# A change to a kernel

A Trainium2 kernel in Tile. Each change is traced through the code before it is run; then its result is given, and at the end why.

## The inputs

From the reference program:

~~~python
D_MODEL = 1024
BATCH = 1
SEQ = 2048
DEPTH = 1
CHUNK = 64
Q_BLOCK = 128
N_MEM = 256
EPS = 1e-6
FOX_HEADS = 8
FOX_HEAD_DIM = 64
FOX_WIDTH = FOX_HEADS * FOX_HEAD_DIM
GDN_HEADS = 4
GDN_HEAD_DIM = 128
GDN_WIDTH = GDN_HEADS * GDN_HEAD_DIM
CONV_K = 4
MEM_HEADS = 4
MEM_HEAD_DIM = 128
MEM_WIDTH = MEM_HEADS * MEM_HEAD_DIM
N_BRANCH = 3
BRANCH_WIDTH = 512
IN_SIZES = (FOX_WIDTH, FOX_WIDTH, FOX_WIDTH, FOX_HEADS, FOX_WIDTH,
            GDN_WIDTH, GDN_WIDTH, GDN_WIDTH, GDN_HEADS, GDN_HEADS, GDN_WIDTH,
            MEM_WIDTH, MEM_WIDTH,
            N_BRANCH * D_MODEL)
N_IN = sum(IN_SIZES)
kernel_name = 'hybrid_fox_gdn_memory_gated_merge'
_drawn_inputs = setup_inputs
def setup_inputs(seed: int = 0) -> dict:
    key = jax.random.key(seed)
    ks = jax.random.split(key, 16)
    f32 = jnp.float32
    x = jax.random.normal(ks[0], (BATCH, SEQ, D_MODEL), f32)
    mem = jax.random.normal(ks[1], (BATCH, N_MEM, D_MODEL), f32)
    norm_g = 1.0 + 0.02 * jax.random.normal(ks[2], (DEPTH, D_MODEL), f32)
    w_in = jax.random.normal(ks[3], (DEPTH, D_MODEL, N_IN), f32) * (D_MODEL ** -0.5)
    b_fg = 1.0 + 3.0 * jax.random.uniform(ks[4], (DEPTH, FOX_HEADS), f32)
    b_merge = 0.02 * jax.random.normal(ks[5], (DEPTH, N_BRANCH * D_MODEL), f32)
    conv_w = jax.random.normal(ks[6], (DEPTH, CONV_K, 3 * GDN_WIDTH), f32) * (CONV_K ** -0.5)
    a_log = jnp.log(jax.random.uniform(ks[7], (DEPTH, GDN_HEADS), f32, 1.0, 16.0))
    dt0 = jnp.exp(jax.random.uniform(ks[8], (DEPTH, GDN_HEADS), f32,
                                     float(np.log(1e-3)), float(np.log(1e-1))))
    dt_bias = dt0 + jnp.log(-jnp.expm1(-dt0))
    gdn_norm_g = 1.0 + 0.02 * jax.random.normal(ks[9], (DEPTH, GDN_HEAD_DIM), f32)
    mem_norm_g = 1.0 + 0.02 * jax.random.normal(ks[10], (DEPTH, D_MODEL), f32)
    w_mem_kv = jax.random.normal(ks[11], (DEPTH, D_MODEL, 2 * MEM_WIDTH), f32) * (D_MODEL ** -0.5)
    w_branch = jax.random.normal(ks[12], (DEPTH, N_BRANCH, BRANCH_WIDTH, D_MODEL), f32) * (BRANCH_WIDTH ** -0.5)
    w_out = jax.random.normal(ks[13], (DEPTH, D_MODEL, D_MODEL), f32) * (0.5 * D_MODEL ** -0.5)
    final_norm_g = 1.0 + 0.02 * jax.random.normal(ks[14], (D_MODEL,), f32)
    return {'x': x, 'mem': mem, 'norm_g': norm_g, 'w_in': w_in, 'b_fg': b_fg,
            'b_merge': b_merge, 'conv_w': conv_w, 'a_log': a_log, 'dt_bias': dt_bias,
            'gdn_norm_g': gdn_norm_g, 'mem_norm_g': mem_norm_g, 'w_mem_kv': w_mem_kv,
            'w_branch': w_branch, 'w_out': w_out, 'final_norm_g': final_norm_g}
def setup_inputs(seed=0):
    import zlib
    import numpy as np
    out = dict(_drawn_inputs(seed))
    spreads = {}
    factors = {'mem': 3.612,
     'norm_g': 8.0,
     'b_merge': 21.69,
     'gdn_norm_g': 64.0,
     'mem_norm_g': 8.0,
     'w_mem_kv': 3.419,
     'final_norm_g': 8.257}
    for name, (base, spread) in spreads.items():
        noise = np.random.default_rng([zlib.crc32(name.encode()), seed]).standard_normal(out[name].shape)
        drawn = base * np.exp(spread * noise) if base else spread * noise
        out[name] = __import__('jax').numpy.asarray(drawn.astype(out[name].dtype))
    for name, factor in factors.items():
        out[name] = (out[name] * factor).astype(out[name].dtype)
    return out
~~~

## The kernel

This version passes the check below. Parts that the changes do not touch are left out, as marked.

~~~python
import collections
import heapq
import itertools
from contextlib import ExitStack
import concourse.bass as bass
import concourse.tile as tile
from concourse import mybir
from concourse.masks import make_identity
from concourse._compat import with_exitstack
F32 = mybir.dt.float32
F32R = mybir.dt.float32r
BF16 = mybir.dt.bfloat16
AF = mybir.ActivationFunctionType
ALU = mybir.AluOpType
AX = mybir.AxisListType
PSUM = bass.MemoryType.PSUM
DRAM = bass.MemoryType.DRAM
P = 128
EPS = 1e-6
INF = float("inf")
class Plan:
    LAT = 0.35
    RATE = 320.0
    def __init__(self):
        self.t = {"act": 0.0, "dve": 0.0, "pool": 0.0}
        self.pe = 0.0
        self.sp = 0.0
        self.bus = 0.0
        self.parts = []
        self.events = []
        self.n = 0
    def at(self, t, fn):
        self.n += 1
        heapq.heappush(self.events, (t, self.n, fn))
    def op(self, eng, dur, after=0.0):
        start = max(self.t[eng], after)
        self.t[eng] = start + dur
        return start + dur + self.LAT
    def act(self, n, after=0.0):
        return self.op("act", 0.17 + 0.00085 * n, after)
    def dve(self, n, after=0.0):
        return self.op("dve", 0.15 + 0.00105 * n, after)
    def pool(self, n, after=0.0):
        return self.op("pool", 0.19 + 0.0022 * n, after)
    def dma(self, kb=0.0, after=0.0):
        start = max(self.pe, self.sp, after)
        self.sp = start + 0.45
        self.bus = max(self.bus, start) + kb / self.RATE
        return max(start + 3.0, self.bus + 2.5)
    def add(self, gen, first=False):
        part = [gen, None]
        try:
            part[1] = next(gen)
        except StopIteration:
            return
        self.parts.insert(0 if first else len(self.parts), part)
    def run(self, last):
        last = [last, next(last)]
        def when(part):
            w = part[1][0]
            return w() if callable(w) else w
        while self.parts or last or self.events:
            while self.events and self.events[0][0] <= self.pe:
                heapq.heappop(self.events)[2]()
            order = self.parts + ([last] if last else [])
            for part in order:
                if when(part) <= self.pe:
                    break
            else:
                self.pe = min([when(part) for part in order] + [e[0] for e in self.events[:1]], default=self.pe)
                if self.pe == INF:
                    raise RuntimeError("the parts wait for each other")
                continue
            self.pe += part[1][1]
            try:
                part[1] = part[0].send(self.pe + self.LAT)
            except StopIteration:
                if part is last:
                    last = None
                else:
                    self.parts.remove(part)
class Feed:
    def __init__(self, pl, n):
        self.pl, self.left, self.asked = pl, n, collections.deque()
    def ask(self, load, use):
        self.asked.append((load, use))
        self.pump()
    def pump(self):
        while self.asked and self.left:
            load, use = self.asked.popleft()
            self.left -= 1
            tile, t = load()
            self.pl.at(t, lambda: self.landed(use, tile))
    def landed(self, use, tile):
        use(tile)
        self.left += 1
        self.pump()
class Stores:
    def __init__(self, pl):
        self.pl, self.q = pl, collections.deque()
    def ask(self, t, fn, tile=True):
        self.q.append((fn, tile))
        self.pl.at(t, lambda: self.go(fn))
    def go(self, fn):
        while any(f is fn for f, _ in self.q):
            self.q.popleft()[0]()
    def leave(self, n):
        while sum(tile for _, tile in self.q) > n:
            self.q.popleft()[0]()
class Ring:
    def __init__(self, pool, tag, n):
        self.pool, self.tag, self.free, self.i = pool, tag, [0.0] * n, 0
    def when(self):
        return self.free[self.i % len(self.free)]
    def take(self, name):
        k = self.i % len(self.free)
        self.i += 1
        self.free[k] = INF
        t = self.pool.tile([P, 512], F32, tag=self.tag, name=name, bufs=len(self.free))
        return t, k
    def done(self, k, t):
        self.free[k] = t
class Banks:
    class User:
        def __init__(self, banks, limit):
            self.banks, self.limit, self.mine = banks, limit, {}
        def when(self):
            t = sorted(self.mine.values())
            return max(min(self.banks.free), t[-self.limit] if len(t) >= self.limit else 0.0)
        def take(self, name):
            b = self.banks
            k = b.free.index(min(b.free))
            for u in b.users:
                u.mine.pop(k, None)
            b.free[k] = self.mine[k] = INF
            return b.pool.tile([P, 512], F32, tag=f"{b.tag}{k}", name=name, bufs=1), k
        def done(self, k, t):
            self.banks.free[k] = self.mine[k] = t
    def __init__(self, pool, tag, n):
        self.pool, self.tag, self.free, self.users = pool, tag, [0.0] * n, []
    def user(self, limit):
        self.users.append(Banks.User(self, limit))
        return self.users[-1]
def later(*ws):
    return lambda: max(w() if callable(w) else w for w in ws)
def four(ps):
    return ps.rearrange("p (a b) -> p a b", a=4)
@with_exitstack
def tile_trunk(ctx, tc, x, mem, norm_g, w_in, w_v, w_lg, b_fg, b_mg, conv_w, a_log, dt_b,
               gdn_g, mem_g, w_kv, w_br, w_out, final_g, out):
    nc = tc.nc
    S, D = x.shape
    NM = mem.shape[0]
    KT = D // P
    NG = S // 512
    NCH = S // P
    CPS = min(8, NCH)
    NSET = NCH // CPS
    pl = Plan()
    const = ctx.enter_context(tc.tile_pool(name="const", bufs=1))
    dram = ctx.enter_context(tc.tile_pool(name="dram", bufs=1, space=DRAM))
    psd = ctx.enter_context(tc.tile_pool(name="psd", bufs=2, space=PSUM))
    rd = Ring(psd, "d", 2)
    def bc(ap, n):
        return ap.unsqueeze(2).to_broadcast([ap.shape[0], ap.shape[1], n])
    ident = const.tile([P, P], F32, name="ident")
    make_identity(nc, ident)
    m32 = const.tile([P, P], F32, name="m32")
# ... lines 169 to 171 left out
    gn_col = const.tile([P, 1], F32, name="gn_col")
    bmg = const.tile([P, 24], F32, name="bmg")
    cw = const.tile([P, 12, 4], F32, name="cw")
    def move(dst, src, kb=0.0, after=0.0):
        nc.sync.dma_start(dst, src)
        return pl.dma(kb, after)
    def load_consts():
        move(gn_col, gdn_g)
        move(bmg, b_mg)
        nc.vector.tensor_scalar(bmg, bmg, 0.5, None, ALU.mult)
        move(cw, conv_w)
    Gt = const.tile([P, NCH, 4], F32, name="Gt")
    Bt = const.tile([P, NCH, 4], F32, name="Bt")
    WQ = const.tile([P, NCH, 4], F32, name="WQ")
    EGL = const.tile([P, NCH, 4], F32, name="EGL")
    dqh = [dram.tile([P, 4, 512], F32, name=f"dqh{g}") for g in range(NG)]
    dql = [dram.tile([P, 4, 512], F32, name=f"dql{g}") for g in range(NG)]
    dkh = [dram.tile([P, 4, 512], F32, name=f"dkh{g}") for g in range(NG)]
    dkl = [dram.tile([P, 4, 512], F32, name=f"dkl{g}") for g in range(NG)]
    dv = [dram.tile([P, 8, 4, P], F32, name=f"dv{g}") for g in range(NG)]
    dza = [dram.tile([P, 4, 512], F32, name=f"dza{g}") for g in range(NG)]
    dzb = [dram.tile([P, 4, 512], F32, name=f"dzb{g}") for g in range(NG)]
    dzm = [dram.tile([P, 4, 512], F32, name=f"dzm{g}") for g in range(NG)]
    dgq = [dram.tile([P, 4, 12, P], F32, name=f"dgq{g}") for g in range(NG)]
    dgt = [dram.tile([P, 24, 512], F32, name=f"dgt{g}") for g in range(NG)]
    dya = [dram.tile([P, 4, 512], F32, name=f"dya{g}") for g in range(NG)]
    dyb = [dram.tile([P, 4, 2, 512], F32, name=f"dyb{g}") for g in range(NG)]
    dym = [dram.tile([P, 4, 2, 512], F32, name=f"dym{g}") for g in range(NG)]
    dpt = [[dram.tile([P, 8, 512], F32, name=f"dpt{n}_{g}") for g in range(NG)] for n in range(2)]
    dF = dram.tile([2, 8, S], F32, name="dF")
    dG = [dram.tile([4, 512], F32, name=f"dG{g}") for g in range(NG)]
    dkq = [dram.tile([P, 8, P], F32, name=f"dkq{c}") for c in range(NCH)]
    dau = [dram.tile([P, 4, 2, P], F32, name=f"dau{c}") for c in range(NCH)]
    dkv = [dram.tile([P, 8, P], F32, name=f"dkv{c}") for c in range(NCH)]
    dblk = [dram.tile([CPS * 16, 1024], F32, name=f"dblk{s}") for s in range(NSET)]
    dinv = [dram.tile([CPS * 16, 2, 1024], F32, name=f"dinv{s}") for s in range(NSET)]
    dL = [dram.tile([2, 512], F32, name=f"dL{n}") for n in range(8 * NG)]
    dR = [dram.tile([512], F32, name=f"dR{n}") for n in range(8 * NG)]
    AHEAD = 0.4
    def rsqrt(pool, dst, src, n, tag, after):
        yield after - AHEAD, 0.0
        s = pool.tile([P, n], F32, tag=tag + "s", name=tag + "s")
        nc.scalar.activation(s, src, AF.Sqrt)
        after = pl.op("act", 1.6, after)
        yield after - AHEAD, 0.0
        r = pool.tile([P, n], F32, tag=tag + "r", name=tag + "r")
        nc.vector.reciprocal(r, s)
        t = pool.tile([P, n], F32, tag=tag + "t", name=tag + "t")
        nc.vector.tensor_mul(t, r, r)
        nc.vector.tensor_mul(t, t, src)
        nc.vector.tensor_scalar(t, t, -0.5, 1.5, ALU.mult, ALU.add)
        nc.vector.tensor_mul(dst, r, t)
        return pl.op("dve", 0.9, after)
    HA = list(range((NG + 1) // 2))
    HB = list(range((NG + 1) // 2, NG))
    sA, sB, sW = ExitStack(), ExitStack(), ExitStack()
    wp = sW.enter_context(tc.tile_pool(name="wp", bufs=2, side="right"))
    hpB = sB.enter_context(tc.tile_pool(name="hpB", bufs=1, side="right"))
    hpA = sA.enter_context(tc.tile_pool(name="hpA", bufs=1, side="right"))
    hh = [(hpA if g in HA else hpB).tile([P, KT, 512], F32R, name=f"hh{g}") for g in range(NG)]
    hl = [(hpA if g in HA else hpB).tile([P, KT, 512], F32R, name=f"hl{g}") for g in range(NG)]
    ps1 = ExitStack()
    psw = ps1.enter_context(tc.tile_pool(name="psw", bufs=3, space=PSUM))
# ... lines 235 to 239 left out
    def load_x(pool, src, row, bufs):
        xt = pool.tile([P, D], F32, tag="xt", name="xt", bufs=bufs)
        return xt, move(xt, src[row: row + P, :], 512)
    def rms_transposed(pool, load, ntile, g_bc, hi, lo, col0, ring, batch, on_dve=(), parts=1):
        tend = 0.0
        for t0 in range(0, ntile, batch):
            ss = pool.tile([P, batch], F32, tag="ss", name="ss")
            xts = []
            t1 = 0.0
            for t in range(t0, t0 + batch):
                xt, td = load(t)
                acc = ss[:, t - t0:t - t0 + 1]
                if t in on_dve:
                    jk = pool.tile([P, D], F32, tag="jkv", name="jkv", bufs=1)
                    nc.vector.scalar_tensor_tensor(jk, xt, 1.0, xt, ALU.mult, ALU.mult, accum_out=acc)
                    t1 = pl.dve(D, td)
                else:
                    n = D // parts
                    sp = acc if parts == 1 else pool.tile([P, parts], F32, tag="sp", name="sp")
                    for q in range(parts):
                        jk = pool.tile([P, n], F32, tag="jk", name="jk", bufs=1)
# ... lines 261 to 263 left out
                    t1 = pl.act(D, td)
                xts.append(xt)
            nc.vector.tensor_scalar(ss, ss, 1.0 / D, EPS, ALU.mult, ALU.add)
            rs = pool.tile([P, batch], F32, tag="rs", name="rs")
# ... lines 268 to 286 left out
    def load_w(src, nm, eng_lo=None):
        kt = src.shape[1]
        cell = []
        def load():
            raw = wp.tile([P, kt, P], F32, tag="wraw", name=f"wr_{nm}")
            return raw, move(raw, src, kt * 64)
        def use(raw):
            hi = wp.tile([P, kt, P], F32R, tag="whi", name=f"wh_{nm}")
            nc.scalar.copy(hi, raw)
            lo = wp.tile([P, kt, P], F32R, tag="wlo", name=f"wl_{nm}")
            t = pl.act(kt * P, pl.pe)
            if eng_lo is None:
                nc.gpsimd.tensor_sub(lo, raw, hi.bitcast(F32))
                t = pl.pool(kt * P, t)
            else:
                eng_lo.tensor_sub(lo, raw, hi.bitcast(F32))
                t = pl.dve(kt * P, t)
            cell.extend((hi, lo, t))
        w_feed.ask(load, use)
        return cell
    def there(*cells):
        return lambda: max(c[2] if c else INF for c in cells)
    def mm3k(ps, wh, wl, xh, xl, k):
        kt = wh.shape[1]
        nc.tensor.matmul(ps, wh[:, k, :], xh[:, k, :], start=(k == 0), stop=False)
        nc.tensor.matmul(ps, wh[:, k, :], xl[:, k, :], start=False, stop=False)
        nc.tensor.matmul(ps, wl[:, k, :], xh[:, k, :], start=False, stop=(k == kt - 1))
    outs = Stores(pl)
    def ev_tile(nm):
        outs.leave(2)
        return wp.tile([P, 512], F32, tag="ev", name=nm, bufs=3)
    def ev_v(g, a, ps):
        full = hpA.tile([P, 544], F32, tag="xb", name="vf", bufs=2)
# ... lines 320 to 330 left out
    def ev_split(dh, dl, i):
        def f(g, ps):
            th = ev_tile("evh").bitcast(F32R)
            nc.scalar.copy(th, ps)
            e = pl.act(512, pl.pe)
            outs.ask(e, lambda: move(dh[g][:, i, :], th.bitcast(F32), 256))
            tl = ev_tile("evl").bitcast(F32R)
            nc.vector.tensor_sub(tl, ps, th.bitcast(F32))
            e = pl.dve(512, e)
            outs.ask(e, lambda: move(dl[g][:, i, :], tl.bitcast(F32), 256))
            return e
        return f
    def ev_silu2(dst, i):
        def f(g, ps):
            t = ev_tile("evt")
            nc.scalar.activation(t, ps, AF.Tanh, scale=0.5)
            nc.vector.scalar_tensor_tensor(t, t, 1.0, ps, ALU.add, ALU.mult)
            e = pl.dve(512, pl.act(512, pl.pe))
            outs.ask(e, lambda: move(dst[g][:, i, :], t, 256))
            return e
        return f
    def ev_gate(i):
        def f(g, ps):
            t = ev_tile("evg")
            nc.scalar.activation(t, ps, AF.Tanh, bias=bmg[:, i:i + 1], scale=0.5)
            e = pl.act(512, pl.pe)
            outs.ask(e, lambda: move(dgt[g][:, i, :], t, 256))
            return e
        return f
    def ev_conv(i, wi):
        prev = [None]
        def f(g, ps):
            xb = hpA.tile([P, 544], F32, tag="xb", name="xb", bufs=2)
# ... lines 364 to 378 left out
        return f
    def ev_silu(dst, i):
        def f(g, ps):
            t = ev_tile("evs")
            nc.scalar.activation(t, ps, AF.Silu)
            e = pl.act(512, pl.pe)
            outs.ask(e, lambda: move(dst[g][:, i, :], t, 256))
            return e
        return f
    def part_norm():
        with tc.tile_pool(name="p0", bufs=2) as p0:
            warm = p0.tile([P, 1], F32, name="warm", bufs=1)
            nc.vector.memset(warm, 1.0)
            nc.scalar.activation(warm, warm, AF.Sqrt)
            g_bc = p0.tile([P, D], F32, name="g_bc", bufs=1)
# ... lines 394 to 407 left out
    def part_logits():
        with tc.tile_pool(name="lg", bufs=1) as lg:
            wraw = lg.tile([P, KT, 16], F32, name="lgraw")
            move(wraw, w_lg, 64)
            wlh = lg.tile([P, KT, P], F32R, name="wlh")
# ... lines 413 to 417 left out
            bias = lg.tile([64, 1], F32, name="lgb")
            coef = lg.tile([64, 1], F32, name="lgc")
            sgn = lg.tile([64, 1], F32, name="lgs")
# ... lines 421 to 429 left out
            rmask = lg.tile([64, 512], F32, name="rmask")
            nc.vector.memset(rmask, 1.0)
            nc.vector.memset(rmask[:, ::P], 0.0)
            loc = lg.tile([64, S], F32, name="loc")
            t0 = pl.op("dve", 3.0, pl.dma()) + 3.0
            for g in range(NG):
# ... lines 436 to 444 left out
                z = lg.tile([64, 512], F32, tag="z", name="z", bufs=2)
# ... lines 446 to 448 left out
                sg = lg.tile([64, 512], F32, tag="sg", name="sg", bufs=2)
                nc.scalar.activation(sg, z, AF.Sigmoid)
                nc.vector.tensor_scalar(z, z, bias, sgn, ALU.add, ALU.mult)
                e = lg.tile([64, 512], F32, tag="e", name="e")
                nc.vector.scalar_tensor_tensor(e, z, -1.0, z, ALU.mult, ALU.min)
                nc.scalar.activation(e, e, AF.Exp)
                p1 = lg.tile([64, 512], F32, tag="p1", name="p1")
                nc.vector.tensor_scalar(p1, e, 1.0, None, ALU.add)
                l1 = lg.tile([64, 512], F32, tag="l1", name="l1")
# ... lines 458 to 477 left out
            tot = lg.tile([8, NCH + 1], F32, name="tot")
            nc.vector.memset(tot, 0.0)
            nc.vector.tensor_copy(tot[:, 1:NCH + 1], loc[0:8, P - 1::P])
            car = lg.tile([8, NCH + 1], F32, name="car")
            one = lg.tile([8, NCH + 1], F32, name="one")
            nc.vector.memset(one, 1.0)
            nc.vector.tensor_tensor_scan(car, one, tot, 0.0, ALU.mult, ALU.add)
            for g in range(NG):
                F = loc[0:8, g * 512:(g + 1) * 512]
# ... lines 487 to 489 left out
                Fh = lg.tile([8, 512], F32R, tag="Fh", name="Fh")
                nc.vector.tensor_copy(Fh, F)
                Fl = lg.tile([8, 512], F32R, tag="Fl", name="Fl")
# ... lines 493 to 497 left out
    NT = NM // P
    msc = float(P) ** -0.5
    mem_s = {"left": 4 * NG, "kv": 0, "q": 0, "pr": 0, "y": 0, "PT": 0, "nready": INF, "ready": INF}
    def split(hi, lo, src, n, after):
        nc.scalar.copy(hi, src)
        nc.vector.tensor_sub(lo, src, hi.bitcast(F32))
        return pl.dve(n, pl.act(n, after))
    def part_memory():
        mks = ExitStack()
        mkv = mks.enter_context(tc.tile_pool(name="mkv", bufs=1))
        for nm in ("mkh", "mkl"):
            mem_s[nm] = mkv.tile([P, 4, NM], F32R, name=nm)
        for nm in ("mvh", "mvl"):
            mem_s[nm] = mkv.tile([P, NT, 4, P], F32R, name=nm)
        with tc.tile_pool(name="mn", bufs=1) as mn:
            mnh = mn.tile([P, KT, NM], F32R, name="mnh")
            mnl = mn.tile([P, KT, NM], F32R, name="mnl")
            g_bc = mn.tile([P, D], F32, name="mg_bc")
# ... lines 516 to 521 left out
        with tc.tile_pool(name="mm", bufs=2) as mp:
# ... lines 523 to 525 left out
    def ev_kv(j):
        def f(g, ps):
            if j < 4:
                e = split(mem_s["mkh"][:, j, :], mem_s["mkl"][:, j, :], ps[:, 0:NM], NM, pl.pe)
                mem_s["kv"] += 1
                return e
            vt = mem_s["mn"].tile([P, NM], F32, tag="vt", name="vt")
            nc.scalar.copy(vt, ps[:, 0:NM])
            e = pl.act(NM, pl.pe)
            pl.add(part_vt(j, vt, e))
            return e
        return f
    def part_vt(j, vt, t2):
        yield later(t2, rc.when), 0.22
        pt, kb = rc.take("ptkv")
        for t in range(NT):
            nc.tensor.transpose(pt[:, t * P:(t + 1) * P], vt[:, t * P:(t + 1) * P], ident)
        rc.done(kb, split(mem_s["mvh"][:, :, j - 4, :], mem_s["mvl"][:, :, j - 4, :],
                          pt[:, 0:NM].rearrange("p (t n) -> p t n", t=NT), NM, pl.pe))
        mem_s["kv"] += 1
    def ev_mem(h):
        def f(g, ps):
            mp = mem_s["mp"]
            qh = mp.tile([P, 512], F32R, tag="mqh", name="mqh")
            ql = mp.tile([P, 512], F32R, tag="mql", name="mql")
            e = split(qh, ql, ps, 512, pl.pe)
            pl.add(part_mem_attn(mem_s["q"], g, h, qh, ql, e))
            mem_s["q"] += 1
            return e
        return f
    def part_mem_attn(n, g, h, qh, ql, tq):
        mp, mkh, mkl, mvh, mvl = (mem_s[n] for n in ("mp", "mkh", "mkl", "mvh", "mvl"))
        yield (lambda: 0.0 if mem_s["pr"] == n and mem_s["y"] >= n - 1 else INF), 0.0
        zm = mp.tile([P, 512], F32, tag="zm", name="zm")
        move(zm, dzm[g][:, h, :], 256)
        prs = []
        for t2 in range(2):
# ... lines 563 to 570 left out
            st = mp.tile([P, 4, 2], F32, tag="mst", name="mst")
# ... lines 572 to 574 left out
            pr = mp.tile([P, 2, NM], F32, tag="pr", name="pr")
# ... lines 576 to 584 left out
        for t2 in range(2):
            pr, t1 = prs[t2]
            yield later(t1, rc.when, lambda: 0.0 if mem_s["PT"] == n else INF), 0.44
            if t2 == 0:
                PTh = mp.tile([P, NT, 512], F32R, tag="PTh", name="PTh", bufs=1)
                PTl = mp.tile([P, NT, 512], F32R, tag="PTl", name="PTl", bufs=1)
# ... lines 591 to 600 left out
        po, kb = rc.take("pom")
# ... lines 602 to 610 left out
        yh = mp.tile([P, 512], F32, tag="yh", name="yh", bufs=1)
# ... lines 612 to 620 left out
    def part_gdn_a():
        with tc.tile_pool(name="ga", bufs=2) as ga:
            nxt = {}
            def load_chunk(c):
                g, cc = divmod(c, 4)
                kqv = ga.tile([P, 12, P], F32, tag="kqv", name="kqv")
                move(kqv, dgq[g][:, cc], 768)
                Gb = ga.tile([P, 4, P], F32, tag="Gb", name="Gb")
                nxt[c] = kqv, Gb, move(Gb, dG[g][:, cc * P:(cc + 1) * P].partition_broadcast(P), 256) + 1.0
            for c in range(NCH):
# ... lines 631 to 637 left out
                gam = ga.tile([P, 4, P], F32, tag="gam", name="gam")
# ... lines 639 to 641 left out
                sm = ga.tile([P, 8, 4], F32, tag="sm", name="sm")
                ssk, ssq, cs, rin, kds, nt, tp = (sm[:, i, :] for i in range(7))
                jk = ga.tile([P, P], F32, tag="gjk", name="gjk")
                KV = ga.tile([P, 8, P], F32, tag="KV", name="KV")
# ... lines 646 to 692 left out
                AU = ga.tile([P, 4, 2, P], F32, tag="AU", name="AU")
# ... lines 694 to 707 left out
                eG = ga.tile([P, 4, P], F32, tag="eG", name="eG")
# ... lines 709 to 721 left out
    def load_wv(pool):
        v_s["w"] = hi, lo = [pool.tile([P, KT, 512], F32R, name=n) for n in ("wvh", "wvl")]
        def piece(i):
            k = slice(2 * i, 2 * i + 2)
            def load():
                raw = wp.tile([P, 2, 512], F32, tag="wraw", name="wr_v")
                return raw, move(raw, w_v[:, k, :], 512)
            def use(raw):
                nc.scalar.copy(hi[:, k], raw)
                nc.gpsimd.tensor_sub(lo[:, k], raw, hi[:, k].bitcast(F32))
                t = pl.pool(1024, pl.act(1024, pl.pe))
                v_s["left"] -= 1
                if not v_s["left"]:
                    v_s["ready"] = t
            w_feed.ask(load, use)
        for i in range(KT // 2):
            piece(i)
    def values_if(ready, must):
        if v_s["done"] or not must and not ready():
            return
        for g in range(NG):
# ... lines 743 to 756 left out
    def part_gdn_inv():
        with tc.tile_pool(name="gi", bufs=1) as gi:
            load_wv(gi)
            NB = CPS * 16
            for s in range(NSET):
                E = gi.tile([NB, 32, 32], F32, tag="bk", name="bk")
# ... lines 763 to 766 left out
                tmp = gi.tile([NB, 32, 32], F32, tag="tmp", name="tmp")
                for i in range(1, 32):
                    yield t1 - AHEAD, 0.0
                    nc.vector.tensor_tensor(tmp[:, 0:i, 0:i], E[:, 0:i, 0:i],
                                            E[:, 0:i, i].unsqueeze(1).to_broadcast([NB, i, i]), ALU.mult)
                    nc.vector.tensor_reduce(E[:, 0:i, i], tmp[:, 0:i, 0:i], AX.X, ALU.add, negate=True)
                    t1 = pl.op("dve", 0.5 + 0.0033 * i * i, t1 - pl.LAT)
                yield t1 - AHEAD, 0.0
                nc.vector.tensor_copy(tmp, E.rearrange("p j i -> p i j"))
                t1 = pl.dve(1024, t1)
                yield t1 + 2.0, 0.0
                move(dinv[s][:, 0], E.rearrange("p j i -> p (j i)"), 512)
                t1 = move(dinv[s][:, 1], tmp.rearrange("p j i -> p (j i)"), 512)
            yield t1 + 1.0, 0.0
            yield (lambda: 0.0 if v_s["done"] else INF), 0.0
    def part_gdn_b():
        gbs = ExitStack()
        gb = gbs.enter_context(tc.tile_pool(name="gb", bufs=1))
        dd = gb.tile([P, 2, 4, P], F32, name="dd")
        nc.gpsimd.memset(dd, 0.0)
        St0 = gb.tile([P, 4, P], F32, tag="St", name="St0", bufs=2)
        nc.gpsimd.memset(St0, 0.0)
        inv = {}
        st = {"S": St0, "lev": 0, "chain": 0, "out": 0}
        def tmp(nm, tag, n):
            return gb.tile([P, 4, P], F32, tag=tag, name=nm, bufs=n)
        def levels():
            for c in range(NCH):
                s, c8 = divmod(c, CPS)
                yield (lambda: 0.0 if st["chain"] >= c - 1 else INF), 0.0
                U = tmp("U", "U", 2)
                move(U, dau[c][:, :, 0, :], 256)
# ... lines 799 to 804 left out
                yield t1, 0.0
                U32 = tmp("U32", "lv", 2)
                nc.gpsimd.tensor_tensor(U32, U, m32.unsqueeze(1).to_broadcast([P, 4, P]), ALU.mult)
                t1 = pl.pool(512, t1)
# ... lines 809 to 811 left out
                for h in range(4):
                    nc.tensor.matmul(pB[:, h], U32[:, h], dd[:, 1, h], start=True, stop=True)
                Bs = tmp("Bs", "lv", 2)
                nc.scalar.copy(Bs, pB)
                t1 = pl.act(512, pl.pe + pl.LAT)
# ... lines 817 to 822 left out
                E = tmp("E", "E", 2)
# ... lines 824 to 831 left out
                ET = gb.tile([64, 4, 64], F32, tag="ET", name="ET")
# ... lines 833 to 840 left out
                B2 = gb.tile([P, 4, 64], F32, tag="B2", name="B2")
# ... lines 842 to 853 left out
        def chain():
            yield pl.pe + 2.0, 0.0
            for c in range(NCH):
                g, cc = divmod(c, 4)
                yield (lambda: 0.0 if st["out"] >= c - 1 else INF), 0.0
                KQ = gb.tile([P, 8, P], F32, tag="KQ", name="KQ")
                move(KQ, dkq[c], 512)
                KV = gb.tile([P, 8, P], F32, tag="KV2", name="KV2")
                move(KV, dkv[c], 512)
                Aq = tmp("Aq", "Aq", 1)
                td = move(Aq, dau[c][:, :, 1, :], 256)
                zb = tmp("zb", "zb", 1)
                move(zb, dzb[g][:, :, cc * P:(cc + 1) * P], 256)
                St = st["S"]
                yield later(td, lambda: inv[c][1] - 1.5 if c in inv else INF, rc.when), 0.88
                E, te = inv[c]
# ... lines 870 to 873 left out
                X = tmp("X", "ch", 3)
                nc.vector.tensor_tensor(X, KV[:, 4:8], pZ, ALU.subtract)
                t1 = pl.dve(512, pl.pe + pl.LAT)
                rc.done(kb, t1)
                Se = tmp("Se", "ch", 3)
                nc.gpsimd.tensor_tensor(Se, St, bc(EGL[:, c, :], P), ALU.mult)
                ts = pl.pool(512, pl.pe)
# ... lines 881 to 885 left out
                Y = tmp("Y", "ch", 3)
# ... lines 887 to 892 left out
                for h in range(4):
                    nc.tensor.matmul(pS[:, h], KV[:, h], Y[:, h], start=True, stop=True)
                Sn = tmp("Sn", "St", 2)
                nc.vector.tensor_tensor(Sn, Se, pS, ALU.add)
                t2 = pl.dve(512, max(pl.pe + pl.LAT, ts))
                rc.done(kb, t2)
                yield later(t1, rg.when), 1.75
                pO, kb = rg.take("pO")
                pO = four(pO)
                for h in range(4):
                    nc.tensor.matmul(pO[:, h], KQ[:, 4 + h], St[:, h], start=True, stop=False)
                    nc.tensor.matmul(pO[:, h], Aq[:, h], Y[:, h], start=False, stop=True)
                st["S"] = Sn
                st["chain"] = c + 1
                pl.add(tail(c, pO, kb, zb))
        def tail(c, pO, kb, zb):
            g, cc = divmod(c, 4)
            so = gb.tile([P, 4], F32, tag="so", name="so")
            jk = gb.tile([P, P], F32, tag="jk2", name="jk2")
            for h in range(4):
                nc.scalar.activation(jk, pO[:, h], AF.Square, accum_out=so[:, h:h + 1])
            t1 = pl.op("act", 1.9, pl.pe + pl.LAT)
            yield t1 - AHEAD, 0.0
            nc.vector.scalar_tensor_tensor(so, so, 1.0 / P, WQ[:, c, :], ALU.mult, ALU.add)
            t1 = pl.op("dve", 0.3, t1)
            ro = gb.tile([P, 4], F32, tag="ro", name="ro")
            t1 = yield from rsqrt(gb, ro, so, 4, "gb", t1)
            ob = tmp("ob", "ob", 1)
            nc.vector.tensor_tensor(ob, pO, bc(ro, P), ALU.mult)
            t1 = pl.dve(512, t1)
            rg.done(kb, t1)
            yield later(t1, rc.when), 0.44
            pR, kb = rc.take("pR")
            pR = four(pR)
            for h in range(4):
                nc.tensor.transpose(pR[:, h], ob[:, h], ident)
            nc.vector.scalar_tensor_tensor(zb, pR, gn_col, zb, ALU.mult, ALU.mult)
            e = pl.dve(512, pl.pe + pl.LAT)
            rc.done(kb, e)
            yield e - AHEAD, 0.0
            hi, lo = ob.bitcast(F32R), zb.bitcast(F32R)
            nc.scalar.copy(hi, zb)
            e = pl.act(512, e)
            nc.gpsimd.tensor_sub(lo, zb, ob)
            e = pl.pool(512, e)
            yield e, 0.0
            for i, v in enumerate((ob, zb)):
                move(dyb[g][:, :, i, cc * P:(cc + 1) * P], v, 256, e)
            st["out"] = c + 1
        pl.add(chain())
        pl.add(levels())
        yield (lambda: 0.0 if st["out"] == NCH else INF), 0.0
        gbs.close()
    def part_fox():
# ... lines 947 to 949 left out
        psx = fs.enter_context(tc.tile_pool(name="psx", bufs=2, space=PSUM))
        ro, rq, banks = Ring(psx, "o", 1), Ring(psx, "q", 1), Banks(psx, "s", 4)
        rs, rp = banks.user(3), banks.user(3)
        LAG = 3
        fx = fs.enter_context(tc.tile_pool(name="fx", bufs=1))
        NK, NQ = 6, 4
        KA = [fx.tile([P, 512], F32R, name=f"KA{i}") for i in range(NK)]
        KB = [fx.tile([P, 512], F32R, name=f"KB{i}") for i in range(NK)]
        QA = [fx.tile([P, 512], F32R, name=f"QA{i}") for i in range(NQ)]
        QB = [fx.tile([P, 512], F32R, name=f"QB{i}") for i in range(NQ)]
        blk = fx.tile([P, 4, P], F32, name="blk")
        Vs = [fx.tile([P, 4, 192], F32R, name=f"Vs{i}") for i in range(NK)]
        ones = fx.tile([P, P], F32R, name="ones")
        mneg = fx.tile([P, 512], F32, name="mneg")
# ... lines 964 to 966 left out
        mnegT = fx.tile([P, P], F32, name="mnegT")
# ... lines 968 to 981 left out
        mts = [fx.tile([P, 100], F32R, name=f"mt{i}") for i in range(2)]
        for i in range(2):
            nc.vector.memset(mts[i].bitcast(F32), 0.0)
        kready, vready, qready, mready = {}, {}, {}, {}
        st = {"s": 0, "pv": 0, "L": 0, "gate": 0}
        NU = 8 * NG
        def kv(h, g):
            return (NG * h + g) % NK
        def free(h, g):
            i = NG * h + g - NK
            return 0 if i < 0 else NG * (i // NG + 1)
        def prep():
            for h in range(8):
                hp, hj = divmod(h, 2)
                r = slice(64 * hj, 64 * hj + 64)
                for g in range(NG):
                    yield (lambda: 0.0 if st["s"] >= free(h, g) else INF), 0.0
                    a, b = KA[kv(h, g)].bitcast(F32), KB[kv(h, g)].bitcast(F32)
                    move(a[64:66], dF[:, h, g * 512:(g + 1) * 512], 4)
                    move(a[0:64], dkh[g][r, hp, :], 128)
                    move(b[0:64], dkh[g][r, hp, :], 128)
                    kready[h, g] = move(b[64:128], dkl[g][r, hp, :], 128)
                    yield (lambda: 0.0 if st["pv"] >= free(h, g) else INF), 0.0
                    V = Vs[kv(h, g)]
                    vready[h, g] = move(V[:, :, 0:128].bitcast(F32), dv[g][:, h], 256)
                    yield vready[h, g], 0.0
        def load_q(n):
            h, G = divmod(n, NG)
            hp, hj = divmod(h, 2)
            r = slice(64 * hj, 64 * hj + 64)
            a, b = QA[n % NQ].bitcast(F32), QB[n % NQ].bitcast(F32)
            move(a[66:68], dF[:, h, G * 512:(G + 1) * 512], 4)
            move(a[0:64], dqh[G][r, hp, :], 128)
            move(b[64:128], dqh[G][r, hp, :], 128)
            qready[n] = move(b[0:64], dql[G][r, hp, :], 128)
        def maxima():
            load_q(0)
            load_q(1)
            for n in range(NU):
                h, G = divmod(n, NG)
                QAn, mt = QA[n % NQ], mts[n % 2]
                nmx = fx.tile([P, 4, NG], F32, tag="nmx", name="nmx", bufs=2)
# ... lines 1024 to 1047 left out
                if n + 2 < NU:
                    yield (lambda: 0.0 if st["s"] >= n + 3 - NQ else INF), 0.0
                    load_q(n + 2)
        z_feed = Feed(pl, 2)
        def sums(n, oS, acc, ta):
            h, G = divmod(n, NG)
            hp, hj = divmod(h, 2)
            r = slice(64 * hj, 64 * hj + 64)
            yield (lambda: ta if st["L"] == n else INF), 0.0
            ah = fx.tile([P, 512], F32R, tag="ah", name="ah", bufs=1)
            al = fx.tile([P, 512], F32R, tag="al", name="al", bufs=1)
# ... lines 1059 to 1068 left out
            def store(t):
                move(dya[G][r, hp, :], oS[0:64], 128, t)
                state["pv"] = max(state["pv"], n + 1)
                stored.add(n)
            if n >= NU - LAST:
                den = fx.tile([64, 512], F32, tag="zl", name="den", bufs=2)
# ... lines 1075 to 1091 left out
            lr = fx.tile([P, 2, 4], F32, tag="lr", name="lr", bufs=4)
            t1 = move(lr, dL[n].rearrange("s (p j) -> p s j", j=4), 4)
            yield t1 + 1.5, 0.0
            rl = fx.tile([P, 4], F32, tag="rl", name="rl", bufs=4)
# ... lines 1096 to 1101 left out
            def load():
                zl = fx.tile([64, 512], F32, tag="zl", name="zl", bufs=2)
                return zl, move(zl, dR[n].partition_broadcast(64), 128)
            def use(zl):
                nc.gpsimd.tensor_mul(oS[0:64], oS[0:64], zl)
                t = pl.pool(512, pl.pe)
                pl.at(t + 0.5, lambda: store(t))
            z_feed.ask(load, use)
        stored = set()
        def low_parts(item, ps, kb, ph, w, t):
            def f():
                plo = fx.tile([P, 512], F32R, tag="pl", name="plo", bufs=LAG + 1)
                nc.vector.tensor_sub(plo[:, 0:w], ps[:, 0:w], ph[:, 0:w].bitcast(F32))
                e = pl.dve(w, t)
                rp.done(kb, e)
                item.extend((plo, e))
            pl.at(t - 0.4, f)
        def values():
            for n in range(NU):
# ... lines 1121 to 1123 left out
                NT = 4 * G + 4
                yield (lambda: mready.get(n, INF) if st["L"] >= n - 2 and st["gate"] >= n - 1 else INF), 0.0
                acc = fx.tile([P, 512], F32, tag="acc", name="acc", bufs=3)
                za = fx.tile([64, 512], F32, tag="za", name="za", bufs=2)
# ... lines 1128 to 1131 left out
                def add(t, c0, w, ph, t1):
                    def f():
                        if t:
                            nc.gpsimd.tensor_add(acc[:, c0:512], acc[:, c0:512], ph[:, 0:w].bitcast(F32))
                        else:
                            nc.gpsimd.tensor_copy(acc, ph.bitcast(F32))
                        fill["ta"] = pl.pool(w, t1)
                    pl.at(t1 - 0.4, f)
                for t in range(NT + LAG):
                    if t < NT:
# ... lines 1142 to 1152 left out
                        ph = fx.tile([P, 512], F32R, tag="ph", name="ph", bufs=LAG + 1)
# ... lines 1154 to 1162 left out
                    if t >= LAG:
# ... lines 1164 to 1171 left out
                        V = Vs[kv(h, t0 // 4)][:, t0 % 4]
# ... lines 1173 to 1175 left out
                oS = fx.tile([P, 512], F32, tag="oT", name="oT", bufs=OB)
# ... lines 1177 to 1189 left out
                def gate(oT=oT, za=za, e=e):
                    nc.gpsimd.tensor_mul(oT, oT, za)
                    pl.pool(512, e)
                    st["gate"] += 1
                pl.at(e - 0.4, gate)
                pl.add(sums(n, oS, acc, fill["ta"]), True)
        OB, LAST = 4, 2
# ... lines 1197 to 1202 left out
    def part_side():
        yield from part_norm()
        yield from part_logits()
        yield from part_memory()
        yield from part_gdn_a()
        yield from part_gdn_inv()
        yield from part_gdn_b()
        yield from part_fox()
    class Job:
        def __init__(self, src, nm, groups, xs, evac, ready=None, eng_lo=None, mark=None, n=512, pre=None):
            self.src, self.nm, self.groups, self.xs, self.evac, self.n, self.pre = src, nm, groups, xs, evac, n, pre
            self.ready, self.eng_lo, self.mark = ready or (lambda g: 0.0), eng_lo, mark
# ... lines 1215 to 1235 left out
    def hx(g):
        return hh[g], hl[g]
    def in_job(j, evac, groups=None, **kw):
        groups = range(NG) if groups is None else groups
        return Job(w_in[j if j < 8 else j - 4], f"in{j}_{list(groups)[0]}", groups, hx, evac, **kw)
    def dense():
# ... lines 1242 to 1284 left out
        def first_half():
            outs.leave(0)
            sA.close()
            state["gates_a"] = True
            yield 0.0, 0.0
# ... lines 1290 to 1295 left out
        bp = bs.enter_context(tc.tile_pool(name="bp", bufs=1, side="right"))
        bx = bxs.enter_context(tc.tile_pool(name="bx", bufs=1, side="right"))
        src_y = [dya, dyb, dym]
        W = {}
        wb_feed, y_feed = Feed(pl, 2), Feed(pl, 2)
        def load_wb(n, d):
            cell = W[n, d] = []
            def load():
                raw = bp.tile([P, 4, P], F32, tag="wbr", name="wbr", bufs=2)
                return raw, move(raw, w_br[n, d], 256)
            def use(raw):
                hi = bp.tile([P, 4, P], F32R, tag=f"wbh{d}", name=f"wbh{d}")
                nc.scalar.copy(hi, raw)
                lo = bp.tile([P, 4, P], F32R, tag=f"wbl{d}", name=f"wbl{d}")
                nc.gpsimd.tensor_sub(lo, raw, hi.bitcast(F32))
                cell.extend((hi, lo, pl.pool(512, pl.act(512, pl.pe))))
            wb_feed.ask(load, use)
        def load_y1(n, g, k):
            cell = []
            if n:
                hi = bp.tile([P, 512], F32R, tag="yh", name="yh", bufs=YB)
                lo = bp.tile([P, 512], F32R, tag="yl", name="yl", bufs=YB)
# ... lines 1318 to 1320 left out
            def load():
                raw = bp.tile([P, 512], F32, tag="yr", name="yr", bufs=2)
                return raw, move(raw, src_y[n][g][:, k, :], 256)
            def use(raw):
                hi = bp.tile([P, 512], F32R, tag="yh", name="yh", bufs=YB)
                lo = bp.tile([P, 512], F32R, tag="yl", name="yl", bufs=YB)
                cell.extend((hi, lo, split(hi, lo, raw, 512, pl.pe)))
            y_feed.ask(load, use)
            return cell
        def load_y(n, g, ks):
            return [load_y1(n, g, k) for k in ks]
        YB, GB, GX = 8, 5, 5
# ... lines 1333 to 1355 left out
        def load_gate(n, g, d, ahead=0):
            if (n, g, d) not in gates:
                parts.leave(GB + GX - 3)
                pool, bufs = next(turn)
                gt = pool.tile([P, 512], F32, tag="gt", name="gt", bufs=bufs)
                move(gt, dgt[g][:, n * 8 + d, :], 256)
                gates[n, g, d] = [gt, None]
            ld = gates[n, g, d]
            if n != 1 and ahead < 2 and ld[1] is None:
                ld[1] = bp.tile([P, 512], F32, tag="pp", name="pp", bufs=3)
                move(ld[1], dpt[n // 2][g][:, d, :], 256)
            return None if ahead else gates.pop((n, g, d))
        def gated(ps, ld):
            gt, pp = ld
            nc.vector.scalar_tensor_tensor(gt, gt, 1.0, ps, ALU.add, ALU.mult)
            e = pl.dve(512, pl.pe + pl.LAT)
            w = e
            if pp is not None:
                nc.gpsimd.tensor_add(gt, gt, pp)
                w = pl.pool(512, e)
            return gt, e, w
        def ev_dram(n, g, d, ps, ld):
            gt, e, w = gated(ps, ld)
            parts.ask(w + 1.0, lambda: move(dpt[2 // (n + 1)][g][:, d, :], gt, 256, w))
            return e
# ... lines 1381 to 1385 left out
        def fox_at(n):
            return lambda: 0.0 if state["pv"] >= n else INF
        ya = {}
        adone = [False] * (NG + 1)
        def load_ya():
            for g in range(NG):
                yield (lambda: 0.0 if (adone[g - 2] if g > 1 else not g or adone[-1]) else INF), 0.0
                for k in range(4):
                    yield fox_at((2 * k + 1) * NG + g + 1), 0.0
                    ya[g, k] = load_y(0, g, [k])[0]
        seq = [(n, g) for n in (1, 2) for g in range(NG)]
        for i, (n, g) in enumerate(seq):
            def mid():
                if i + 1 < len(seq):
                    nxt.append(load_y(*seq[i + 1], range(4)))
                else:
                    pl.add(load_ya())
            yield from branch(n, g, nxt.pop(0), rd, ev_dram, mid, seq[i + 1] if i + 1 < len(seq) else None)
        def load_pair(u, d):
            g, v = divmod(u, 2)
            cs = slice(256 * v, 256 * v + 256)
            gt = bp.tile([P, 2, 256], F32, tag="gt", name="gt", bufs=GB)
            move(gt, dgt[g][:, d:d + 2, cs], 256)
            pp = bp.tile([P, 2, 256], F32, tag="pp", name="pp", bufs=3)
            move(pp, dpt[0][g][:, d:d + 2, cs], 256)
            pairs.append((gt, pp))
        parts.leave(0)
        pairs, todo = collections.deque(), collections.deque((u, d) for u in range(2 * NG) for d in range(0, 8, 2))
# ... lines 1414 to 1417 left out
        psf = ctx.enter_context(tc.tile_pool(name="psf", bufs=2, space=PSUM))
        ra, ro = Ring(psf, "a", 3), Ring(psf, "b", 3)
        f3 = ctx.enter_context(tc.tile_pool(name="f3", bufs=1))
        woh = f3.tile([P, KT, D], F32R, name="woh")
        wol = f3.tile([P, KT, D], F32R, name="wol")
        fg = f3.tile([P, D], F32, name="fg")
        wo = {}
        wo_feed = Feed(pl, 2)
        def load_wo(k):
            def load():
                raw = f3.tile([P, D], F32, tag="ld3", name="wor", bufs=2)
                return raw, move(raw, w_out[k], 512)
            def use(raw):
                nc.scalar.copy(woh[:, k], raw)
                t = pl.act(D, pl.pe)
                lo = nc.gpsimd if k % 2 else nc.vector
                lo.tensor_sub(wol[:, k], raw, woh[:, k].bitcast(F32))
                wo[k] = pl.pool(D, t) if k % 2 else pl.dve(D, t)
            wo_feed.ask(load, use)
        wo_left = collections.deque(range(KT))
        merged = {}
        def halves(u, d, n, v, after):
            mh, ml = merged[u][0:2]
            nc.scalar.activation(mh[:, d:d + n], v, AF.Copy, scale=0.5)
            nc.vector.scalar_tensor_tensor(ml[:, d:d + n], v, 0.5, mh[:, d:d + n].bitcast(F32), ALU.mult, ALU.subtract)
            merged[u][2] = pl.dve(256 * n, pl.act(256 * n, after))
        def new_merged(u):
            merged[u] = [f3.tile([P, KT, 256], F32R, tag=t, name=t, bufs=2) for t in ("mh", "ml")] + [0.0]
        def branch_half(u):
# ... lines 1447 to 1451 left out
            for d in range(0, 8, 2):
# ... lines 1453 to 1455 left out
                for _ in range(min(2, len(wo_left))):
                    load_wo(wo_left.popleft())
                    if not wo_left:
                        move(fg, final_g.partition_broadcast(P), 512)
                gt, pp = pairs.popleft()
# ... lines 1461 to 1474 left out
        tiles = {"on": 0, "done": 0}
        def finish(row, xt, s2, e):
            yield e - AHEAD, 0.0
            ss = f3.tile([P, 1], F32, tag="ss3", name="ss3", bufs=2)
            nc.vector.tensor_tensor(ss, s2[:, 0:1], s2[:, 1:2], ALU.add)
            nc.vector.tensor_scalar(ss, ss, 1.0 / D, EPS, ALU.mult, ALU.add)
            rs = f3.tile([P, 1], F32, tag="rs3", name="rs3", bufs=2)
# ... lines 1482 to 1489 left out
        def out_half(u):
            mh, ml, tm = merged.pop(u)
            for t in range(2):
                row = u * 256 + t * P
                n = tiles["on"]
                yield (lambda: 0.0 if tiles["done"] >= n - 1 else INF), 0.0
                tiles["on"] += 1
                xt = f3.tile([P, D], F32, tag="x3", name="x3", bufs=2)
# ... lines 1498 to 1500 left out
                s2 = f3.tile([P, 2], F32, tag="s23", name="s23", bufs=2)
                for hf in range(2):
# ... lines 1503 to 1513 left out
                    if jk is None:
                        jk = f3.tile([P, D], F32, tag="ld3", name="jk3", bufs=2)
# ... lines 1516 to 1526 left out
def _layout(i):
    import numpy as np
    c = np.ascontiguousarray
    w = np.asarray(i["w_in"])[0]
    wd = np.concatenate([w[:, 0:1024], w[:, 1544:3592], w[:, 3600:]], axis=1)
    wl = np.concatenate([w[:, 1536:1544], w[:, 3592:3600]], axis=1)
    def chunks(m):
        k, n = m.shape
        return c(m.reshape(k // P, P, n // P, P).transpose(2, 1, 0, 3))
    wb = np.asarray(i["w_branch"])[0]
    return {
        "x": c(np.asarray(i["x"])[0]),
        "mem": c(np.asarray(i["mem"])[0]),
        "norm_g": c(np.asarray(i["norm_g"])[0]),
        "w_in": chunks(wd),
        "w_v": c(w[:, 1024:1536].reshape(8, P, 512).transpose(1, 0, 2)),
        "w_lg": c(wl.reshape(8, P, 16).transpose(1, 0, 2)),
        "b_fg": c(np.asarray(i["b_fg"]).reshape(8, 1)),
        "b_mg": c(np.asarray(i["b_merge"]).reshape(24, P).T),
        "conv_w": c(np.asarray(i["conv_w"])[0].reshape(4, 12, P).transpose(2, 1, 0)),
        "a_log": c(np.asarray(i["a_log"]).reshape(4, 1)),
        "dt_b": c(np.asarray(i["dt_bias"]).reshape(4, 1)),
        "gdn_g": c(np.asarray(i["gdn_norm_g"]).reshape(P, 1)),
        "mem_g": c(np.asarray(i["mem_norm_g"])[0]),
        "w_kv": chunks(np.asarray(i["w_mem_kv"])[0]),
        "w_br": c(np.stack([chunks(wb[n]) for n in range(3)])),
        "w_out": c(np.asarray(i["w_out"])[0].reshape(8, P, 1024)),
        "final_g": c(np.asarray(i["final_norm_g"])),
    }
def kernel(**inputs):
# ... lines 1557 to 1560 left out
    for name, a in _layout(inputs).items():
        arrays[f"in_{name}"] = a
        args.append(nc.dram_tensor(f"in_{name}", a.shape, mybir.dt.from_np(a.dtype), kind="ExternalInput").ap())
    S, D = arrays["in_x"].shape
    args.append(nc.dram_tensor("out_0", (S, D), F32, kind="ExternalOutput").ap())
# ... lines 1566 to 1570 left out
~~~

## The check

Each version is built for the chip and then run in the instruction-level simulator with its race detector on. The run must end, and the outputs must be finite and agree with the reference within bounds. A version can fail by a data race, a semaphore race, a deadlock, NaN or inf, wrong values, a read of memory that it has not written, or a refusal by the build. The simulator fills memory that was never written with NaN and refuses most reads of bytes that still belong to an earlier tile. Tile gives a tile its slot at its first write; tiles of one tag take their slots in the order in which the code first writes them, while other ready work may be reordered; a deadlock over slots is found when the kernel is built. The race detector takes semaphore waits and drains, with what follows from them, as order. Queue order serves between TensorE's matmuls and transposes, except in the row-tile case below; on another engine it does not order a compute instruction's write after an earlier compute instruction's read, whatever the distance. It also counts as data races, when nothing orders them, two engines on one PSUM bank and 32-partition quadrant, reads included; two matmuls from different row tiles of one tiling mode into one bank and quadrant; and two Pool instructions in which different Q7 cores both read or both write the same 16 partitions, the cores being counted from each operand's start partition. A wait on an engine's compute instruction covers its earlier compute instructions. Most reads of SBUF or PSUM bytes last written under another tensor's name are refused, padding included.

## Change 1, to the kernel above

~~~diff
--- before.py
+++ after.py
@@ -862,8 +862,6 @@
                 move(KV, dkv[c], 512)
                 Aq = tmp("Aq", "Aq", 1)
                 td = move(Aq, dau[c][:, :, 1, :], 256)
-                zb = tmp("zb", "zb", 1)
-                move(zb, dzb[g][:, :, cc * P:(cc + 1) * P], 256)
                 St = st["S"]
                 yield later(td, lambda: inv[c][1] - 1.5 if c in inv else INF, rc.when), 0.88
                 E, te = inv[c]
@@ -904,9 +902,12 @@
                     nc.tensor.matmul(pO[:, h], Aq[:, h], Y[:, h], start=False, stop=True)
                 st["S"] = Sn
                 st["chain"] = c + 1
-                pl.add(tail(c, pO, kb, zb))
-        def tail(c, pO, kb, zb):
+                pl.add(tail(c, pO, kb))
+        def tail(c, pO, kb):
             g, cc = divmod(c, 4)
+            yield (lambda: 0.0 if st["out"] == c else INF), 0.0
+            zb = tmp("zb", "zb", 1)
+            move(zb, dzb[g][:, :, cc * P:(cc + 1) * P], 256)
             so = gb.tile([P, 4], F32, tag="so", name="so")
             jk = gb.tile([P, P], F32, tag="jk2", name="jk2")
             for h in range(4):
@@ -1524,6 +1525,13 @@
         bs.close()
     pl.add(part_side())
     pl.run(dense())
+    last = {}
+    for i in list(nc.cur_bb.bb.instructions):
+        if isinstance(i, mybir.Instruction) and "Pool" not in type(i).__name__:
+            if i.engine in last:
+                tc.add_manual_dep(i, last[i.engine].name, mybir.DependencyInfo(
+                    mybir.DependencyClass.NoSync, mybir.DependencyReason.DATA), reason="order")
+            last[i.engine] = i
 def _layout(i):
     import numpy as np
     c = np.ascontiguousarray
~~~

### Trace

1. The hunks in order.
 - Hunk 1, `chain`: removes the first write of `zb` (tag "zb", `bufs=1`, [P,4,P]) and its DMA from `dzb[g]`.
 - Hunk 2, `chain` and `tail`: `tail` loses the argument `zb`. It gains a first yield on `st["out"] == c`, then allocates `zb` and moves the same slice of `dzb[g]`.
 - Hunk 3, end of `tile_trunk`: walks the recorded instructions, skips type names with "Pool", and adds a NoSync edge from each instruction to its predecessor on the same engine. No tag, bank or shape changes.

2. Who writes `zb` before its first read? In `tail`, `move(zb, dzb[g][:, :, cc * P:(cc + 1) * P], 256)` precedes `scalar_tensor_tensor(zb, pR, gn_col, zb, ...)`. `g, cc = divmod(c, 4)` stands above the new yield. For c=0 this is `dzb[0]`, columns 0:128; for c=7, `dzb[1]`, columns 384:512; for c=15, `dzb[3]`, columns 384:512. The view [P,4,128] equals the tile. The tracked DMA write orders the Vector read, so nothing unwritten is read here.

3. Can the new yield stop the planner? `Plan.add` runs a generator to its first yield, so `tail(c)` now emits nothing at once.
 - c=0: `st["out"]` is 0, the wait returns 0.0, and the tail runs.
 - c=1: chain 1 needs `st["out"] >= 0` and may run while tail 0 is open; tail 1 waits for `st["out"] = 1`, tail 0's last statement.
 - c=7: chain 7 needs out >= 6; tail 7 starts at out == 7.
 - c=15: tail 15 sets out to 16, and the outer wait for `NCH` ends.
 Out rises by one from each tail, so equality cannot be jumped over. `c` is a parameter of `tail`, so the lambda binds the right value.

4. Does the delayed tail hold a PSUM slot that an earlier tail needs? `pO` comes from `rg` and is freed by `rg.done(kb, t1)` after the `ob` multiply. The size of `rg` is left out. With one slot, chain c+1 waits at `rg.when` for tail c, which waits only for tail c-1, which takes no further `rg` slot. With two slots the same holds. `pR` uses `rc`; the chain frees each `rc` slot after its evacuation, without waiting for a tail. No cycle arises. `Ring.done` follows the emitted reader, so a later take comes after all reads of the old bank.

5. What does hunk 3 do to slots? Before, ready work could pass a write that waited for its slot. Now each engine follows recorded order. A first write is safe if every access to the tile it displaces was recorded earlier; otherwise a slot wait can form a cycle. This is the serious question.

6. The old `zb` is the model case: chain 1 recorded `move(zb)` at out >= 0, before tail 0's last `move(dyb..., zb)` on the same SP queue, with one slot. Under a frozen order that would be a cycle. In the new code `zb` for c is recorded after `st["out"] = c`, which follows both `dyb` moves of c-1. Closed.

7. The other single tags of the tail are `so`, `jk2`, `ro`, `ob` and the `rsqrt` tags. Tails are now serial, so `so` of c=1 is written only after the `ro` work of c=0 was recorded. `ob` (F32R view included) is last read by the `dyb` move of c-1, recorded before out advances. Closed, and tighter than before.

8. Chain and levels tags:
 - `KQ`, `KV2`, `Aq`, one slot each: last read by the matmuls into `pS` and `pO`, recorded before the next trip.
 - `St`, two slots: `Sn` of trip c displaces the state that trip c-1 read, and that trip's `pO` matmuls are recorded.
 - `U` and `E`, two slots: `levels` trip c waits for `st["chain"] >= c - 1`, so chain c-2 has read its `E`.
 - `ch`, three slots: `X`, `Se`, `Y` of one trip are used inside it, and the next `X` displaces a finished one.
 Middle lines of `chain` are left out; those printed close.

9. Other stages under frozen order:
 - `ev`: `outs.leave(2)` flushes the stores before a third tile.
 - `wraw`, `wbr`, `yr`: `landed` calls `use` before raising `left`; the printed feeds allow 2 with 2 slots, while the creation of `w_feed` is left out.
 - `acc`, 3 slots: the gate `st["L"] >= n - 2`. `za`, 2 slots: `st["gate"] >= n - 1`.
 - `ah`, `al`: `st["L"] == n`. `x3`, 2 slots: `tiles["done"] >= n - 1`.
 - `zm`, 2 slots: `mem_s["y"] >= n - 1`.
 - `ph`, 4 slots: the value matmul of t is recorded in trip t+3, before `ph` of t+4.
 These gates keep recorded order consistent with slot order.

10. Less certain tags: `pr` (2 slots, two per item) depends on left-out lines between the score part and `PT`; `vt` depends on `part_vt` running before the next `ev_kv` evacuation, which parts being taken before `last` favours; `whi`, `mqh` and `oT` have gates in left-out lines; of the shared `zl`/`den`, the printed `z_feed` gates `zl` alone. These stay open, not found faulty.

11. Is the edge's direction right? The call takes the dependent first and the name of the one it follows second; `i` follows `last[i.engine]`. All edges point backward in recorded order, as data dependencies do, so edges alone form no cycle. The pool markers are filtered out.

12. Could a NoSync edge replace a real wait between adjacent instructions, such as `tensor_mul(t, r, r)` followed by `tensor_mul(t, t, src)`? The Trainium skill's Vector page says same-engine program order does not make a read-after-write safe, so a lost wait would be a race. The call records an additional edge; no printed line drops the tracked dependency. How two records for one pair merge is not shown, so some risk remains.

13. PSUM and numbers: no matmul, flag or arithmetic operand changed. Delayed Square reads of `pO` see the same bank, still held. SBUF size is unchanged.

14. Weighing: the riskiest new access is the single-slot `move(zb, ...)` under frozen SP order, closed by `yield (lambda: 0.0 if st["out"] == c else INF), 0.0`. The remaining danger is a slot cycle in a tag with unseen gates, met at build, and then the merging of edges. The printed gates point to recorded order being slot-safe, so the forecast is that it passes, with deadlock as the leading alternative.

Verdict before the run: it passes the check (chance of passing: 66 in 100).

### Result

The version passed the check. It also gave the right result on a Trainium2 chip.

## Why change 1 passed

A near version deadlocked:

~~~text
DeadlockException: Deadlock detected!
Tile zb_9505 (needed by I-9506, InstDMACopy from kernel.py::177) is waiting for a slot of tag 'zb' (without tag= or offset=, a tile's tag is its name) of pool 'gb' (bufs=1); all of that tag's slots are held by zb_9301.
Tile ob_9754 (needed by I-9755, InstTensorTensor from kernel.py::926) is waiting for a slot of tag 'ob' (without tag= or offset=, a tile's tag is its name) of pool 'gb' (bufs=1); all of that tag's slots are held by ob_9558.
If the tiles on a line above must be live at the same time, raise bufs= for their tag or give some of them another tag.
  line 1571, in kernel: with tile.TileContext(nc) as tc:
~~~

From that version to this one:

~~~diff
--- before.py
+++ after.py
@@ -173,11 +173,6 @@
     bmg = const.tile([P, 24], F32, name="bmg")
     cw = const.tile([P, 12, 4], F32, name="cw")
-    queue = []
     def move(dst, src, kb=0.0, after=0.0):
-        i = nc.sync.dma_start(dst, src).ins
-        if queue:
-            tc.add_manual_dep(i, queue.pop().name, mybir.DependencyInfo(
-                mybir.DependencyClass.NoSync, mybir.DependencyReason.DATA), reason="order")
-        queue.append(i)
+        nc.sync.dma_start(dst, src)
         return pl.dma(kb, after)
     def load_consts():
@@ -868,6 +863,4 @@
                 Aq = tmp("Aq", "Aq", 1)
                 td = move(Aq, dau[c][:, :, 1, :], 256)
-                zb = tmp("zb", "zb", 1)
-                move(zb, dzb[g][:, :, cc * P:(cc + 1) * P], 256)
                 St = st["S"]
                 yield later(td, lambda: inv[c][1] - 1.5 if c in inv else INF, rc.when), 0.88
@@ -910,7 +903,10 @@
                 st["S"] = Sn
                 st["chain"] = c + 1
-                pl.add(tail(c, pO, kb, zb))
-        def tail(c, pO, kb, zb):
+                pl.add(tail(c, pO, kb))
+        def tail(c, pO, kb):
             g, cc = divmod(c, 4)
+            yield (lambda: 0.0 if st["out"] == c else INF), 0.0
+            zb = tmp("zb", "zb", 1)
+            move(zb, dzb[g][:, :, cc * P:(cc + 1) * P], 256)
             so = gb.tile([P, 4], F32, tag="so", name="so")
             jk = gb.tile([P, P], F32, tag="jk2", name="jk2")
@@ -1530,4 +1526,11 @@
     pl.add(part_side())
     pl.run(dense())
+    last = {}
+    for i in list(nc.cur_bb.bb.instructions):
+        if isinstance(i, mybir.Instruction) and "Pool" not in type(i).__name__:
+            if i.engine in last:
+                tc.add_manual_dep(i, last[i.engine].name, mybir.DependencyInfo(
+                    mybir.DependencyClass.NoSync, mybir.DependencyReason.DATA), reason="order")
+            last[i.engine] = i
 def _layout(i):
     import numpy as np
~~~

The riskiest place is the single slot of tag `zb`. The last hunk gives each non-Pool-named instruction an edge to its predecessor on its engine, so SP DMAs keep recorded order. A tile's first write must then be recorded after the accesses on its own engine that free its slot.

The near version also ordered the SP DMAs, through `queue` in `move`, but recorded `move(zb, dzb[g]...)` in `chain`. There `st["out"] >= c - 1` lets trip c+1 record it while `tail(c)` is open. The load waited for the slot, while the `dyb` stores that release `zb` and `ob` stood behind it on SP. The message shows the slot waits, and the order on SP comes from the code: zb_9505, needed by the InstDMACopy I-9506, waits on zb_9301; ob_9754 waits on ob_9558. By the numbering, ob_9558 likely belongs to the tail of zb_9301.

Now `yield (lambda: 0.0 if st["out"] == c else INF), 0.0` precedes the load, and `st["out"] = c + 1` follows both `dyb` moves. Recorded order and slot order agree. The rule comes from the code and the message. The version passed the check and gave the right result on the chip.

The trace in hindsight. Steps 5 and 6 decided it: frozen order needs the releasing accesses on the same engine recorded first, and the old `zb` placement is the case that cycles. The near run confirms it.

Step 9 is false where it says "`outs.leave(2)` flushes the stores before a third tile". With two stores pending, `2 > 2` is false and nothing is flushed; the forced flush first comes before a fourth tile, which still fits `bufs=3`.

Step 4 did not see the size of `rg` and argued for one slot and for two. Step 10 left `pr`, `vt`, `whi`, `mqh`, `oT` and `zl`/`den` open, and step 12 left the merging of edges open. The pass settles that no slot cycle arose in this build and that the edges cost no needed wait that the check could see; it does not show the unseen gates.

To carry over. When a change pins an engine's instructions to recorded order, check for each reused tag that the next tile's first write is recorded after the last access of the tile it displaces, above all for `bufs=1` tiles loaded and stored on the same queue.
